# A change to a kernel

A Trainium2 kernel in raw Bass. Each change is traced through the code before it is run; then its result is given, and at the end why.

## The inputs

From the reference program:

~~~python
D_MODEL = 1024
BATCH = 1
SEQ = 256
DEPTH = 1
D_MIX = D_MODEL
ATTN_WIDTH = D_MIX // 2
CONV_WIDTH = D_MIX - ATTN_WIDTH
N_HEADS = 8
HEAD_DIM = ATTN_WIDTH // N_HEADS
CONV_KERNEL = 31
MOBA_BLOCK = 256
MOBA_TOPK = 3
Q_CHUNK = 64
ROPE_THETA = 10000.0
D_FF = -(-8 * D_MODEL // (3 * 256)) * 256
EPS = 1e-6
D_IN = 3 * ATTN_WIDTH + 2 * CONV_WIDTH
DEPTH_2 = 2
CHUNK = 64
HEAD_DIM_2 = 64
D_FF_2 = 2816
Q_BLOCK = 128
DSA_Q_BLOCK = 32
A_HEADS = D_MODEL // (4 * HEAD_DIM_2)
A_VDIM = 2 * HEAD_DIM_2
B_HEADS = D_MODEL // (2 * HEAD_DIM_2)
IDX_HEADS = 8
IDX_DIM = 32
TOPK_MAX = 256
C_HEADS = D_MODEL // HEAD_DIM_2
C_LEFT_CHUNKS = 8
MAX_REL = 256
REL_TABLE = MAX_REL + CHUNK
MIX_WIDTH = A_HEADS * A_VDIM + B_HEADS * HEAD_DIM_2
EVEN_SIZES = (2 * A_HEADS * HEAD_DIM_2, 2 * A_HEADS * HEAD_DIM_2, A_HEADS * A_VDIM,
              B_HEADS * HEAD_DIM_2, B_HEADS * HEAD_DIM_2, B_HEADS * HEAD_DIM_2,
              IDX_HEADS * IDX_DIM, IDX_DIM, IDX_HEADS)
def setup_inputs(seed=0):
    out = dict(first_inputs(seed))
    for name, value in second_inputs(seed + 1).items():
        if name != "x":
            out[name + "_2"] = value
    return out
def setup_inputs(seed=0):
    import zlib
    import numpy as np
    out = dict(_drawn_inputs(seed))
    spreads = {}
    factors = {'q_norm_g': 7.378,
     'k_norm_g': 6.8,
     'even_subln_2': 64.0,
     'odd_rel_bias_2': 4.661,
     'glu_b': 2.872,
     'conv_ln_g': 3.061,
     'norm2_g': 3.788,
     'norm_g_2': 3.266}
    for name, (base, spread) in spreads.items():
        noise = np.random.default_rng([zlib.crc32(name.encode()), seed]).standard_normal(out[name].shape)
        drawn = base * np.exp(spread * noise) if base else spread * noise
        out[name] = __import__('jax').numpy.asarray(drawn.astype(out[name].dtype))
    for name, factor in factors.items():
        out[name] = (out[name] * factor).astype(out[name].dtype)
    return out
~~~

## The kernel

This version passes the check below. Parts that the changes do not touch are left out, as marked.

~~~python
import math
from contextlib import ExitStack
import numpy as np
import concourse.bass as bass
from concourse import mybir
F32 = mybir.dt.float32
F32R = mybir.dt.float32r
ALU = mybir.AluOpType
ACT = mybir.ActivationFunctionType
AX = mybir.AxisListType
P = 128
S = 256
T = S // P
D = 1024
KT = D // P
# ... lines 16 to 21 stand in the diff
SLOTS = 6
LEAD = SLOTS - 1
TAPS = 31
# ... lines 25 to 30 left out
def host_tables():
    def rope(dim):
# ... lines 33 to 46 left out
def build(nc, a, out, phases):
    stack = ExitStack()
    with stack:
        def sb(name, shape, dt=F32):
            return stack.enter_context(nc.sbuf_tensor(name, shape, dt))
        def sem(name):
            return stack.enter_context(nc.semaphore(name))
        raw = sb("raw", [P, RAWS, UNIT])
        w_hi = sb("w_hi", [P, SLOTS, UNIT], F32R)
        w_lo = sb("w_lo", [P, SLOTS, UNIT], F32R)
        x_sb = sb("x_sb", [P, T, D])
        t_both = sb("t_both", [P, KT, 2, S], F32R)
        t_hi, t_lo = t_both[:, :, 0, :], t_both[:, :, 1, :]
# ... lines 60 to 67 left out
        rope = sb("rope", [P, T, 192])
# ... lines 69 to 74 left out
        psum = stack.enter_context(nc.psum_tensor("psum", [P, 8, 512], F32))
        bank = [psum[:, i, :] for i in range(8)]
        def wv(at, *shape):
            n = int(np.prod(shape))
            v = ws[:, at:at + n]
            if len(shape) == 1:
                return v
            names = "abcd"[:len(shape)]
            return v.rearrange(f"p ({' '.join(names)}) -> p {' '.join(names)}",
                               **{c: s for c, s in zip(names, shape)})
# ... lines 85 to 107 left out
        for ph in phases:
            if ph["kind"] != "mix":
                continue
            if ph["which"] == "first":
# ... lines 112 to 125 left out
                val = lambda i: (w, 2 * HW + UC * i, UC, ("v", v[:, :, UC * i:UC * (i + 1)]))
# ... lines 127 to 129 left out
            elif ph["which"] == "even":
                bq, bk, aq, ak = (wv(2560 + 1024 * i, 4, S) for i in range(4))
                av, bv = wv(6656, T, HW), wv(7680, T, HW)
                iq, ik = wv(8704, 2, S), wv(9216, S)
# ... lines 134 to 138 left out
                V["L"] = attention_plan(
                    16, lambda h: heads64((aq, bq)[h // 8], h % 8), lambda h: heads64((ak, bk)[h // 8], h % 8),
                    lambda h, kt: (av[:, kt, 128 * (h // 2):128 * (h // 2) + 128] if h < 8
                                   else bv[:, kt, 64 * h - 512:64 * h - 512 + wide4(h)]),
# ... lines 143 to 145 left out
                                  else table_mask(sel[:, 0:128], sel[:, 128:384]))(h, t), h0)
                V["L"].update(qz=(wv(2304, S), wv(9872, S)), q2=lambda h: (aq, bq)[h // 8][:, h % 8 // 2, :],
                              k2=lambda h: (ak, bk)[h // 8][:, h % 8 // 2, :], z0=0)
# ... lines 149 to 161 stand in the diff
                bias = wv(8448, 4, 256)
                V = dict(bias=bias, q=q, k=k, o=[wv(2304 + 512 * g, T, 256) for g in range(4)])
                def reversed_bias(h, t):
                    n = P * (t + 1)
                    b = bias[:, h % 4, 0:n]
                    return bass.AP(b.tensor, b.offset + n - 1, [list(b.ap[0]), [-1, n]])
                V["L"] = attention_plan(16, lambda h: heads64(q, h), lambda h: heads64(k, h),
                                        lambda h, kt: v[:, kt, 64 * h:64 * h + wide4(h)],
                                        lambda h, t: bank[6 + h // 4 % 2][:, 256 * t + 64 * (h % 4):256 * t + 64 * (h % 4) + wide4(h)],
                                        reversed_bias, h0, bias=True)
# ... lines 172 to 178 stand in the diff
        raw_in = [sem(f"raw_in{i}") for i in range(RAWS)]
        half_in = sem("half_in")
        half_hi = sem("half_hi")
# ... lines 182 to 193 left out
        spread_ok = sem("spread_ok")
        halves_out = sem("halves_out")
        diff_ok = sem("diff_ok")
# ... lines 197 to 202 stand in the diff
        x_ready = sem("x_ready")
        sq_done = sem("sq_done")
        ms_ready = sem("ms_ready")
# ... lines 206 to 226 left out
        bank_free = [sem(f"bank_free{i}") for i in range(4)]
        roped = sem("roped")
        rope_T = sem("rope_T")
        rope_kept = sem("rope_kept")
# ... lines 231 to 256 left out
        idx_added = sem("idx_added")
        bias_in = [sem(f"bias_in{i}") for i in range(4)]
        bias_set = sem("bias_set")
# ... lines 260 to 265 stand in the diff
        for ph in phases:
            ph["n0"] = n_units
            if ph["kind"] == "ffn":
                ph["f"] = n_ffn
                n_ffn += 1
# ... lines 271 to 283 stand in the diff
            ph["after"] = n_units
            ph["lo0"] = n_lo
            if ph.get("take") in ("add", "post"):
                ph["x0"] = n_x
                n_x += 2 * T
            n_lo += {"edge": 2 * T * (ph.get("g") is not None), "ffn": 0, "mix": 4}[ph["kind"]]
            n_rstd += {"edge": T * (ph.get("take") == "post") + T * (ph.get("g") is not None), "ffn": 0,
# ... lines 291 to 293 left out
        for ph, following in zip(phases, phases[1:]):
# ... lines 295 to 300 left out
        GLU_B, DW_B, LN_G, LN_B = 0, 8, 12, 16
        PARTS = CHUNKS + 1
        WIDE = CHUNKS - 3
        def col_src(w, c0, nc_=UC):
            return w.rearrange("(k p) n -> p k n", p=P)[:, :, bass.ds(c0, nc_)]
        def row_src(w, r0):
            return w[bass.ds(r0, UC), :].rearrange("(r p) n -> p r n", p=P)
        def raw_view(n, w, by_rows=False):
            v = raw[:, n % RAWS, 0:KT * w]
            return v.rearrange("p (r n) -> p r n", r=2) if by_rows else v.rearrange("p (k n) -> p k n", k=KT)
# ... lines 311 to 316 stand in the diff
            g, kind, c = i // 4, i % 2, i % 4 // 2
            return ph["n0"] + 4 + 2 * g + kind, 2 * (g % 2) + kind, g, kind, c
        ACT_CT, ACT_PE, DVE_PE = 1, 3, 2
        SINGLES = 11
# ... lines 321 to 327 left out
        def _(sp):
            def load(n, src, width=UC, by_rows=False, turn=0):
                if n >= RAWS:
                    sp.wait_ge(lo_done, n - RAWS + 1 + SLOTS * turn)
                sp.dma_start(raw_view(n, width, by_rows), src).then_inc(raw_in[n % RAWS], 16)
            for t in range(T):
                sp.dma_start(x_sb[:, t, :], a["x"][0, t * P:(t + 1) * P, :]).then_inc(x_in[t], 16)
            for ph in phases:
                n = ph["n0"]
                if ph["kind"] == "mix":
                    for w, c0, width, _ in ph["units"]:
                        if n == 0:
                            src = col_src(w, c0)
                            sp.dma_start(raw_view(0, UC)[:, 0:KT // 2, :], src[:, 0:KT // 2, :]).then_inc(half_in, 16)
                            sp.dma_start(raw_view(0, UC)[:, KT // 2:KT, :], src[:, KT // 2:KT, :]).then_inc(raw_in[0], 16)
# ... lines 343 to 348 left out
                elif ph["kind"] == "ffn":
                    load(n, col_src(ph["wg"], 0))
                    load(n + 1, col_src(ph["wu"], 0))
                    with sp.Fori(0, CHUNKS // 2) as i:
                        for j in range(2):
                            m = n + 2 + 3 * j
                            c0 = i * (2 * UC) + (1 + j) * UC
# ... lines 356 to 361 left out
        def _(act):
# ... lines 363 to 366 left out
            cur = [0]
# ... lines 368 to 373 left out
            def split_to(n):
                while cur[0] < min(n, N_UNITS):
                    split_hi(cur[0], widths.get(cur[0], UC))
                    cur[0] += 1
# ... lines 378 to 456 left out
            def ffn(ph):
                n0, c0 = ph["n0"], PARTS * ph["f"]
# ... lines 459 to 479 left out
                def last_silu(t):
# ... lines 481 to 484 left out
                    ts = slice(t * UC, (t + 1) * UC)
                    nc.scalar.activation(f_s[:, 0, ts], bank[4 + t][:, 0:UC], ACT.Silu).then_inc(silu_done, 1)
# ... lines 487 to 510 left out
                last_hi(1)
            def keep_rope(role, b):
                r = nx(rope_T) - 1
# ... lines 514 to 524 stand in the diff
            def keep_pt(L, h):
                act.wait_ge(pt_done, L["h0"] + h + 1)
                if h >= 2:
# ... lines 528 to 537 left out
            def mix_first(ph):
                V, n0, units = ph["views"], ph["n0"], ph["units"]
                L = V["L"]
                made = [0]
                def gate(j):
                    act.wait_ge(unit_used, n0 + j + 1)
                    b, i = ph["bank"][j], units[j][3][1]
                    for c in range(2):
                        ct = 2 * i + c
                        ins = nc.scalar.activation(V["sig"][:, ct, :], bank[b][:, c * S:(c + 1) * S], ACT.Sigmoid,
                                                   bias=p_col[:, GLU_B + 4 + ct:GLU_B + 5 + ct])
                    ins.then_inc(bank_free[b], 1)
                def taps(n):
                    for tap in range(made[0], made[0] + n):
                        for i, ct in enumerate((ACT_CT, ACT_PE)):
                            at = tap - i * SINGLES
                            if at < 0:
                                continue
                            src, w = V["hpad"][:, ct, at:at + S], tap_col[:, 4 * at + ct:4 * at + ct + 1]
                            if at == 0:
                                act.wait_ge(bank_free[1], ph["left"][1 + 2 * i])
                                ins = nc.scalar.activation(V["acc"][:, ct, :], src, ACT.Identity, scale=w, bias=p_col[:, DW_B + ct:DW_B + ct + 1])
                            else:
                                if tap > 2 and i == 0:
                                    act.wait_ge(tap_added, tap - 2)
                                ins = nc.scalar.activation(V["product"][:, tap % 2, i, :], src, ACT.Copy, scale=w)
# ... lines 564 to 738 left out
            def group_hi(g, b):
# ... lines 740 to 742 left out
                else:
                    nc.scalar.activation(t_hi[:, 2 * g:2 * g + 2, :], bank[b].rearrange("p (a s) -> p a s", a=2), ACT.Copy).then_inc(t_hi_ok, 1)
            def mix_odd(ph):
# ... lines 746 to 754 stand in the diff
                        act.wait_ge(unit_used, n + 1)
                    else:
                        act.wait_ge(first_half_done, 2 * g + kind + 1)
                    nc.scalar.activation(V["qk"[kind]][:, 2 * g + c, :], bank[b][:, c * S:(c + 1) * S], ACT.Copy,
# ... lines 759 to 776 left out
            act.dma_start(g_line, phases[0]["g"].unsqueeze(0)).then_inc(line_in, 16)
# ... lines 778 to 788 left out
        def _(pool):
# ... lines 790 to 823 left out
            for ph in phases:
# ... lines 825 to 836 left out
                elif ph["kind"] == "mix" and ph["which"] == "first":
# ... lines 838 to 852 left out
                    def build(n):
                        cols = tap_col.rearrange("p (k c) -> p k c", c=4)
                        for p in range(built[0], built[0] + n):
# ... lines 856 to 858 left out
                            shape = [P, hi - lo, P]
# ... lines 860 to 886 left out
                elif ph["kind"] == "mix" and ph["which"] == "even":
                    V, L, r0 = ph["views"], ph["views"]["L"], ph["r0"]
                    pool.wait_ge(rope_kept, r0 + 2)
                    for j in range(2, 4):
# ... lines 891 to 897 stand in the diff
                        if h == 12:
                            inv_root(st[:, 36:40])
                        if h == 13:
                            pool.wait_ge(rope_T, r0 + 10)
                            next_rows(True)
                elif ph["kind"] == "mix":
# ... lines 904 to 906 left out
                    for h in range(18):
# ... lines 908 to 915 left out
                        for half in range(2):
                            n = 256 - 64 * (1 - half)
                            pool.dma_start(bias[64 * half:64 * half + 64, h % 4, 256 - n:256],
                                           bass.AP(row.tensor, row.offset, [[1, 64], [1, n]])).then_inc(bias_in[h % 4], 16)
        @block.tensor
        def _(pe):
# ... lines 922 to 925 left out
            def three(o, lh, ll, rh, rl, start, stop):
                nc.tensor.matmul(o, lh, rh, start=start, stop=False)
                nc.tensor.matmul(o, lh, rl, start=False, stop=False)
                return nc.tensor.matmul(o, ll, rh, start=False, stop=stop)
# ... lines 930 to 954 left out
            def low_weights_last(out, ts, wh, wl):
                for k in range(KT):
                    tile_ready(0, k)
                    nc.tensor.matmul(out, t_hi[:, k, ts], wh(k), start=k == 0, stop=False)
                    nc.tensor.matmul(out, t_lo[:, k, ts], wh(k), start=False, stop=False)
                return lambda: [nc.tensor.matmul(out, t_hi[:, k, ts], wl(k), start=False, stop=k == KT - 1) for k in range(KT)]
            def first_tile_pair(n, b):
                pe.wait_ge(hi_done, n + 2)
                finish = low_weights_last(bank[b][:, :], slice(0, P), lambda k: pair_cols(w_hi, n, k), lambda k: pair_cols(w_lo, n, k))
                pe.wait_ge(lo_done, n + 2)
                finish()
            def first_tile(n, b, at):
                pe.wait_ge(hi_done, n + 1)
                wh, wl = w_cols(n)
                finish = low_weights_last(bank[b][:, at:at + UC], slice(0, P), lambda k: wh[:, k, :], lambda k: wl[:, k, :])
                pe.wait_ge(lo_done, n + 1)
                finish()
            def by_tokens_tile(n, b, t, width=UC, at=None):
                pe.wait_ge(lo_done, n + 1)
                wh, wl = w_cols(n, width)
                ts = slice(t * P, (t + 1) * P)
                at = t * UC if at is None else at
                for k in range(KT):
                    tile_ready(t, k)
                    mm = three(bank[b][:, at:at + width], t_hi[:, k, ts], t_lo[:, k, ts], wh[:, k, :], wl[:, k, :], k == 0, k == KT - 1)
                return mm
            def by_channels_wide(n, b, turn=0):
                pe.wait_ge(lo_done, n + 1 + turn * SLOTS)
                wh, wl = w_cols(n)
                for c in range(2):
                    o, cs = bank[b + c], slice(c * P, (c + 1) * P)
                    for k in range(KT):
                        mm = nc.tensor.matmul(o[:, :], wh[:, k, cs], t_both[:, k, :, :].rearrange("p a s -> p (a s)"),
                                              start=k == 0, stop=k == KT - 1)
                        if k == 0:
# ... lines 990 to 1009 stand in the diff
                for h in range(2):
                    for r in range(2):
                        mm = three(bank[2 * t + h][:, :], lh(r, t), ll(r, t), wh[:, r, h * 512:(h + 1) * 512],
                                   wl[:, r, h * 512:(h + 1) * 512], False, r == 1)
                    mm.then_inc(unit_used if h else last_half, 1)
            def by_rows(n, lh, ll, first=False, last=False, turn=0, tiles=range(T), rs=range(2)):
                pe.wait_ge(lo_done, n + 1 + turn * SLOTS)
# ... lines 1017 to 1024 left out
                elif T - 1 in tiles:
                    mm.then_inc(unit_used, 1)
                elif last:
                    mm.then_inc(summed0, 1)
            def edge(ph):
# ... lines 1030 to 1051 left out
            def turn_x(ph, t):
                if ph["g"] is None:
                    return
                for k in range(KT):
                    if k % 4 == 0:
                        pe.wait_ge(xn_ready, nx(xn_ready))
                    mm = nc.tensor.transpose(bank[ph["xb"][t] + k // 4][:, (k % 4) * P:(k % 4 + 1) * P],
                                             xn[:, t, k * P:(k + 1) * P], ident[:, :])
                    if k % 4 == 3:
                        mm.then_inc(x_T, 1)
            def ffn(ph):
                n0, c0 = ph["n0"], PARTS * ph["f"]
# ... lines 1064 to 1096 left out
                by_tokens_pair(n0, 5, 1).then_inc(unit_used, 2)
                by_tokens_pair(n0 + 2, 7, 1, lambda: turn_f(0, 0)).then_inc(unit_used, 2)
# ... lines 1099 to 1110 left out
                for t in range(T):
                    by_tokens_pair(n0 + 3 * last - 1, 4 + t, t).then_inc(unit_used if t else half_used, 2 if t else 1)
# ... lines 1113 to 1115 left out
                    if t:
                        turn_x(ph["next"], 0)
                    down(n0 + 3 * last + 2, last, last + t, last=True, tiles=(t,), halves=t and ph["next"]["g"] is None)
            def turn_rope(V, role, b):
                r = nx(roped) - 1
                pe.wait_ge(roped, r + 1)
                for p in range(1 if role[0] == "tail" else 2):
                    for t in range(T):
# ... lines 1124 to 1144 stand in the diff
                q, k = L["q"](h), L["k"](h)
                if "qz" in L:
                    pe.wait_ge(qz_ok, L["z0"] + h + 1)
# ... lines 1148 to 1170 left out
            def group_rows(ph, lo0, u, t, rs=range(2)):
# ... lines 1172 to 1175 left out
                else:
                    part = lambda f: lambda r, t: f[:, 2 * u + r, t * P:(t + 1) * P]
                    hi, lo = part(t_hi), part(t_lo)
                by_rows(ph["n0"] + len(ph["units"]) + u, hi, lo, first=u == 0, last=u == 3, tiles=(t,), rs=rs)
            def mix_even(ph):
                V, n0, r0 = ph["views"], ph["n0"], ph["r0"]
                L, units, left = V["L"], ph["units"], ph["left"]
                lo0 = seen[id(t_lo_ok)]
                def tile(u, t):
# ... lines 1185 to 1193 stand in the diff
                        pe.wait_ge(rope_kept, r0 + r - 1)
                    if r == 9:
                        pe.wait_ge(t_lo_ok, lo0 + 1)
                    turn_rope(V, units[u][3], rope_bank(r))
                def index(h):
                    if h == 0:
                        pe.wait_ge(rope_kept, r0 + 2)
                    if h < 4:
                        pe.wait_ge(ikz_first if h < 2 else ikz_ok, h % 2 + 1)
                    if h >= 2:
                        pe.wait_ge(idx_relu, h - 1)
                    q, k = V["iq"][:, h // 4, :], V["ikz"][:, h % 4, :]
                    o = bank[4 + h % 2]
                    nc.tensor.matmul(o[:, 0:128], q[:, 0:128], k[:, 0:128], start=True, stop=True)
                    nc.tensor.matmul(o[:, 128:384], q[:, 128:256], k, start=True, stop=True).then_inc(idx_done, 1)
                def scores(h):
                    if h == 0:
                        pe.wait_ge(idx_relu, 8)
                    if h % 4 == 0:
                        pe.wait_ge(rope_kept, r0 + 4 + h // 2)
# ... lines 1214 to 1216 left out
                def values(h):
                    if h % 4 == 0:
                        u = (4, 7, 10, 13)[h // 4]
                        pe.wait_ge(bank_free[ph["bank"][u]], left[u])
# ... lines 1221 to 1223 left out
                        pe.wait_ge(halves_out, 2)
                    if h == 12:
                        pe.wait_ge(t_lo_ok, lo0 + 2)
# ... lines 1227 to 1233 stand in the diff
                    tile(4 + i // 2, i % 2)
                    if i in turned_after:
                        turned(turned_after[i])
                    if i < 4:
                        index(2 * i)
                        index(2 * i + 1)
# ... lines 1240 to 1249 left out
                for u in (12, 13):
                    pe.wait_ge(bank_free[ph["bank"][u]], left[u])
# ... lines 1252 to 1265 left out
                pe.wait_ge(rope_kept, r0 + 10)
# ... lines 1267 to 1278 left out
                turn_x(ph["next"], 0)
                rows(3, 1, (1,))
                nx(t_lo_ok, 4)
# ... lines 1282 to 1288 stand in the diff
                    pe.wait_ge(lo_done, n + 1)
# ... lines 1290 to 1296 stand in the diff
                    for k in range(KT):
                        mm = three(bank[b][:, c * S:(c + 1) * S], wh[:, k, c * P:(c + 1) * P], wl[:, k, c * P:(c + 1) * P],
                                   t_hi[:, k, :], t_lo[:, k, :], k == 0, k == KT - 1)
                    mm.then_inc(unit_used if c else first_half_done, 1)
# ... lines 1301 to 1349 left out
            def mix_first(ph):
                V, n0, left = ph["views"], ph["n0"], ph["left"]
                L, units = V["L"], ph["units"]
# ... lines 1353 to 1368 left out
                def turned(u):
                    r = seen.get(id(roped), 0)
                    if r >= 1:
                        pe.wait_ge(rope_kept, r)
                    turn_rope(V, units[u][3], 7)
# ... lines 1374 to 1451 left out
        def _(dve):
# ... lines 1453 to 1457 left out
            def step(ins):
                steps[0] += 1
                ins.then_inc(dve_step, 1)
                return steps[0]
            def link(ins):
                dve.wait_ge(dve_step, step(ins))
            cur = [0]
            def split_lo(n, width=UC, turn=0):
                dve.wait_ge(hi_done, n + 1 + turn * SLOTS)
                w = KT * width
                nc.vector.tensor_tensor(w_lo[:, n % SLOTS, 0:w], raw[:, n % RAWS, 0:w], w_hi[:, n % SLOTS, 0:w].bitcast(F32),
                                        ALU.subtract).then_inc(lo_done, 1)
            def split_to(n):
# ... lines 1471 to 1477 stand in the diff
                if take == "post" and t == 0:
                    dve.wait_ge(grow_in, nx(grow_in, 16))
                ending = t and ph["g"] is None
                if t == 0:
                    dve.wait_ge(summed0, seen[id(summed0)])
                elif not ending:
                    dve.wait_ge(unit_used, ph["after"])
# ... lines 1485 to 1488 left out
                if take == "add":
                    for h in range(2):
                        hv = slice(h * 512, (h + 1) * 512)
                        nc.vector.tensor_tensor(x_sb[:, t, hv], bank[2 * t + h], x_sb[:, t, hv], ALU.add).then_inc(x_ready, 1)
                    nx(x_ready, 2)
                elif take == "post":
# ... lines 1495 to 1498 left out
                    dve.wait_ge(sq_done, nx(sq_done))
                    nc.vector.tensor_scalar(st[:, 8 + t:9 + t], st[:, 4 + 2 * t:5 + 2 * t], st[:, 5 + 2 * t:6 + 2 * t], EPS,
# ... lines 1501 to 1506 stand in the diff
                        hv = slice(h * 512, (h + 1) * 512)
                        nc.vector.scalar_tensor_tensor(out=x_sb[:, t, hv], in0=yg[:, t, hv], scalar=st[:, 8 + t:9 + t],
                                                       in1=x_sb[:, t, hv], op0=ALU.mult, op1=ALU.add).then_inc(x_ready, 1)
                    nx(x_ready, 2)
                if between:
                    between()
# ... lines 1513 to 1528 left out
            def edge_turned(ph, t):
                if ph["g"] is None:
                    return
                for half in range(2):
                    dve.wait_ge(t_hi_ok, nx(t_hi_ok))
                    ks, ts = slice(4 * half, 4 * half + 4), slice(t * P, (t + 1) * P)
                    nc.vector.tensor_tensor(t_lo[:, ks, ts], bank[ph["xb"][t] + half].rearrange("p (k s) -> p k s", k=4),
                                            t_hi[:, ks, ts].bitcast(F32), ALU.subtract).then_inc(t_lo_ok, 1)
            def input_edge(ph):
# ... lines 1538 to 1545 left out
                def turned(t, half):
                    dve.wait_ge(t_hi_ok, 2 * t + half + 1)
                    ks, ts = slice(4 * half, 4 * half + 4), slice(t * P, (t + 1) * P)
                    nc.vector.tensor_tensor(t_lo[:, ks, ts], bank[ph["xb"][t] + half].rearrange("p (k s) -> p k s", k=4),
                                            t_hi[:, ks, ts].bitcast(F32), ALU.subtract).then_inc(t_lo_ok, 1)
# ... lines 1551 to 1563 left out
                nc.vector.tensor_tensor(w_lo[:, 0, h], raw[:, 0, h], w_hi[:, 0, h].bitcast(F32), ALU.subtract).then_inc(half_lo, 1)
# ... lines 1565 to 1568 left out
            def edge(ph):
                if ph["take"] == "input":
                    input_edge(ph)
                    dve.wait_ge(half_lo, 1)
                    dve.wait_ge(hi_done, 1)
                    h = slice(UNIT // 2, UNIT)
                    nc.vector.tensor_tensor(w_lo[:, 0, h], raw[:, 0, h], w_hi[:, 0, h].bitcast(F32), ALU.subtract).then_inc(lo_done, 1)
# ... lines 1576 to 1578 left out
                if not ph["early"]:
                    edge_x(ph, 0)
                edge_turned(ph, 0)
                if ph["take"] == "add" and not ph["early"]:
                    split_to(ph["after"] + 2)
                    edge_x(ph, 1, lambda: split_to(ph["after"] + 3))
                    split_to(ph["after"] + 4)
# ... lines 1586 to 1591 stand in the diff
                edge_turned(ph, 1)
            def ffn(ph):
                n0, c0 = ph["n0"], PARTS * ph["f"]
                def chunk(c, turn=0):
# ... lines 1596 to 1604 left out
                    dve.wait_ge(silu_done, c0 + c + 1 + turn * 2)
# ... lines 1606 to 1608 left out
                    dve.wait_ge(prodhi_done, c0 + c + 1 + turn * 2)
                    nc.vector.tensor_tensor(f_lo[:, b, :], f_p[:, b, :], f_hi[:, b, :].bitcast(F32), ALU.subtract)\
                        .then_inc(prodlo_done, 1)
                def last_prod(t):
                    dve.wait_ge(silu_done, c0 + CHUNKS + t)
                    ts = slice(t * UC, (t + 1) * UC)
                    nc.vector.tensor_tensor(f_p[:, 0, ts], bank[4 + t][:, UC:2 * UC], f_s[:, 0, ts], ALU.mult).then_inc(prod_done, 1)
                def last_lo(t):
                    dve.wait_ge(prodhi_done, c0 + CHUNKS + t)
                    nc.vector.tensor_tensor(tile_of(f_lo[:, 0, :], t), bank[4 + t][:, 0:S].rearrange("p (c s) -> p c s", c=2),
                                            tile_of(f_hi[:, 0, :], t).bitcast(F32), ALU.subtract).then_inc(prodlo_done, 1)
# ... lines 1620 to 1624 left out
                def first_lo(c):
                    dve.wait_ge(prodhi_done, c0 + 1 + c)
                    nc.vector.tensor_tensor(f_lo[:, c, :], bank[4 + 2 * c][:, :], f_hi[:, c, :].bitcast(F32), ALU.subtract).then_inc(prodlo_done, 1)
# ... lines 1628 to 1644 left out
                edge_x(ph["next"], 0, late=lambda: last_prod(1))
                last_lo(1)
                split_to(n0 + 3 * CHUNKS + 3)
            def rope_parts(ph, j, tab):
                _, _, width, role = ph["units"][j]
                dim = role[1]
# ... lines 1651 to 1666 stand in the diff
                nc.vector.tensor_tensor(s_[:, :, :, hd:dim], x[:, :, :, 0:hd], sin[:, :, :, hd:dim], ALU.mult)\
                    .then_inc(bank_free[b], 1)
                dve.wait_ge(bank_free[b], ph["left"][j])
                return r, c_, s_, qr[:, r % 2, :, :].rearrange("p t (h d) -> p t h d", d=dim)
            def rope_unit(ph, j, tab):
                role = ph["units"][j][3]
                r, c_, s_, dst = rope_parts(ph, j, tab)
                if r >= 2:
                    dve.wait_ge(rope_T, r - 1)
                if role[0] == "tail":
                    four = [P, T, 4, role[1]]
                    nc.vector.tensor_tensor(dst[:, :, 0:4, :], c_.broadcast_to(four), s_.broadcast_to(four), ALU.add).then_inc(roped, 1)
                else:
                    nc.vector.tensor_tensor(dst, c_, s_, ALU.add).then_inc(roped, 1)
            def maxima(L, h):
# ... lines 1682 to 1686 left out
                for t, (lo, hi) in enumerate(((0, 128), (128, 384))):
                    c = 2 * h + t
                    ins = nc.vector.tensor_tensor_reduce(
                        out=s_buf[:, h % 2, lo:hi], in0=bank[4][:, lo:hi], in1=L["mask"](h, t), scale=-L["scale"],
                        scalar=3e38, op0=ALU.add, op1=ALU.min, accum_out=L["nmax"][:, c:c + 1])
                ins.then_inc(nmax_ok, 1)
# ... lines 1693 to 1697 left out
            def mix_first(ph):
# ... lines 1699 to 1701 left out
                at, last, parts = [0], {}, {}
                def taps(n):
                    for tap, ct in DVE_TAPS[at[0]:at[0] + n]:
                        src, w = V["hpad"][:, ct, tap:tap + S], tap_col[:, 4 * tap + ct:4 * tap + ct + 1]
                        acc = bank[2][:, ct // 2 * S:(ct // 2 + 1) * S]
                        final = (tap + 1, ct) not in DVE_TAPS
                        if tap == 0:
                            ins = nc.vector.tensor_scalar(acc, src, w, p_col[:, DW_B + ct:DW_B + ct + 1], ALU.mult, ALU.add)
                        else:
                            dve.wait_ge(dve_step, last[ct])
                            ins = nc.vector.scalar_tensor_tensor(out=V["acc"][:, ct, :] if final else acc, in0=src, scalar=w, in1=acc,
# ... lines 1713 to 1718 left out
                def glu(j):
# ... lines 1720 to 1722 left out
                    for c in range(2):
                        ct = 2 * i + c
                        ins = nc.vector.scalar_tensor_tensor(
# ... lines 1726 to 1826 left out
            def take_eight(V):
                for t, (lo, hi) in enumerate(tiles):
                    ins = nc.vector.max(out=st[:, 144 + 8 * t:152 + 8 * t], in_=V["sel"][:, lo:hi])
                link(ins)
                for t, (lo, hi) in enumerate(tiles):
                    ins = nc.vector.match_replace(out=V["sel"][:, lo:hi], in_to_replace=st[:, 144 + 8 * t:152 + 8 * t],
                                                  in_values=V["sel"][:, lo:hi], imm_value=TAKEN)
                link(ins)
            def group_out(L, g, o, b):
                rs = inverse_sums(L, 4 * g, 4 * g + 4).rearrange("p (h t) -> p t h", t=T)
                nc.vector.tensor_tensor(o.rearrange("p t (h d) -> p t h d", d=64), bank[b].rearrange("p (t h d) -> p t h d", t=T, d=64),
                                        rs.unsqueeze(3).broadcast_to([P, T, 4, 64]), ALU.mult).then_inc(o_ready, 1)
            def group_lo(g, b):
                dve.wait_ge(t_hi_ok, nx(t_hi_ok))
                if g < 2:
                    nc.vector.tensor_tensor(f_lo[:, g, :], bank[b][:, :], f_hi[:, g, :].bitcast(F32), ALU.subtract).then_inc(t_lo_ok, 1)
                else:
                    ks = slice(2 * g, 2 * g + 2)
                    nc.vector.tensor_tensor(t_lo[:, ks, :], bank[b].rearrange("p (a s) -> p a s", a=2), t_hi[:, ks, :].bitcast(F32),
                                            ALU.subtract).then_inc(t_lo_ok, 1)
            def mix_even(ph):
                V, n0 = ph["views"], ph["n0"]
                L = V["L"]
# ... lines 1850 to 1857 stand in the diff
                def halves(g):
                    rs = inverse_sums(L, 4 * g, 4 * g + 4).rearrange("p (q c t) -> p q c t", c=2, t=T)
                    link(nc.vector.tensor_scalar(rs[:, :, 1, :], rs[:, :, 1, :], st[:, 24:25], None, ALU.mult))
                    for c in range(2):
                        ins = nc.vector.tensor_tensor(
# ... lines 1863 to 1865 left out
                    ins.then_inc(halves_out, 1)
                def difference(g):
                    dve.wait_ge(halves_out, g + 1)
                    nc.vector.tensor_tensor(V["oa"][g], V["oa"][g], V["oa1"][g], ALU.subtract).then_inc(diff_ok, 1)
# ... lines 1870 to 1873 left out
                def head_scale(g):
# ... lines 1875 to 1878 left out
                    nc.vector.tensor_tensor(oa[g], oa[g], subln[:, :].unsqueeze(1).broadcast_to([P, 4, P]), ALU.mult).then_inc(o_ready, 1)
# ... lines 1880 to 1904 left out
                take(1)
                maxima(L, 3)
# ... lines 1907 to 1912 stand in the diff
                rope_of(8)
                take(1)
                maxima(L, 7)
# ... lines 1916 to 1928 stand in the diff
                maxima(L, 9)
                rope_of(11)
# ... lines 1931 to 1975 left out
            def setup():
# ... lines 1977 to 1980 left out
                for i in range(2):
                    ins = nc.vector.tensor_tensor_reduce(out=f_s[:, i, 0:64], in0=lam_in[:, 128 * i:128 * i + 64],
# ... lines 1983 to 1985 left out
                for i in range(2):
# ... lines 1987 to 1989 left out
                    ins = nc.vector.tensor_tensor(qk_rope[:, i, :, 96:128], rope[:, :, 96:128], g[:, :, 0:32], ALU.mult)
# ... lines 1991 to 2009 left out
    def edge(take, g, row=None, scale=None):
# ... lines 2011 to 2035 left out
~~~

## The check

Each version is built for the chip and then run in the instruction-level simulator with its race detector on. The run must end, and the outputs must be finite and agree with the reference within bounds. A version can fail by a data race, a semaphore race, a deadlock, NaN or inf, wrong values, a read of memory that it has not written, or a refusal by the build. The simulator fills memory that was never written with NaN and refuses most reads of bytes that still belong to an earlier tile.

## Change 1, to the kernel above

~~~diff
--- before.py
+++ after.py
@@ -16,6 +16,7 @@
 FF = 2816
 UC = 256
 UNIT = KT * UC
+IC = (UC + 40) // 2
 CHUNKS = FF // UC
 HW = 512
 RAWS = 3
@@ -149,13 +150,16 @@
                 h0 += 16
                 w = a["even_w_in_2"][0]
                 at = 3 * HW
-                turned = lambda c0, dst, i: (w, c0 + UC * i, UC, ("rope", 64, dst[:, 2 * i:2 * i + 2, :], None))
-                val = lambda c0, dst, i: (w, c0 + UC * i, UC, ("v", dst[:, :, UC * i:UC * (i + 1)]))
-                ph["units"] = [(w, 6 * HW, UC, ("rope", 32, iq, None)), (w, 6 * HW + UC, 40, ("tail", 32, ik, None)),
-                               turned(0, aq, 0), turned(HW, ak, 0), val(2 * HW, av, 0), turned(0, aq, 1), turned(HW, ak, 1), val(2 * HW, av, 1),
-                               turned(at, bq, 0), turned(at + HW, bk, 0), val(at + 2 * HW, bv, 0),
-                               turned(at, bq, 1), turned(at + HW, bk, 1), val(at + 2 * HW, bv, 1)]
-                ph["bank"] = [0, 1, 2, 3] + [j % 2 for j in range(10)]
+                b_qk, a_qk = (wv(2560 + 2048 * i, 2, 4, S) for i in range(2))
+                def turned(c0, qk, i):
+                    tile_rows = lambda t: qk[:, :, 2 * i:2 * i + 2, t * P:(t + 1) * P].rearrange("p u c s -> p c u s")
+                    return [(w, c0 + HW * t + UC * i, UC, ("rope", 64, tile_rows(t), t)) for t in range(T)]
+                val = lambda c0, dst, i: [(w, c0 + UC * i, UC, ("v", dst[:, :, UC * i:UC * (i + 1)]))]
+                ph["units"] = ([(w, 6 * HW, IC, ("rope", 32, iq, None)), (w, 6 * HW + IC, IC, ("tail", 32, ik, None))]
+                               + turned(0, a_qk, 0) + val(2 * HW, av, 0) + turned(0, a_qk, 1) + val(2 * HW, av, 1)
+                               + turned(at, b_qk, 0) + val(at + 2 * HW, bv, 0) + turned(at, b_qk, 1) + val(at + 2 * HW, bv, 1))
+                ph["bank"] = [1, 1, 0, 3] + [j % 2 for j in range(10)]
+                ph["pairs"] = [2, 5, 8, 11]
                 ph["w_out"] = a["even_w_out_2"][0]
             else:
                 q, k, v = wv(2304, 8, S), wv(4352, 8, S), wv(6400, T, D)
@@ -172,7 +176,10 @@
                 V["L"].update(qz=(wv(9472, S), wv(9728, S)), q2=lambda h, q=q: q[:, h // 2, :], k2=lambda h, k=k: k[:, h // 2, :], z0=16)
                 h0 += 16
                 w = a["odd_w_in_2"][0]
-                ph["units"] = ([(w, 2 * D + UC * i, UC, ("v", v[:, :, UC * i:UC * (i + 1)])) for i in range(4)]
+                ph["bank"] = [0, 2, 1, 3]
+                ph["pairs"] = [0, 2]
+                ph["units"] = ([(w, 2 * D + UC * i, UC, ("v", v[:, i % 2, HW * (i // 2):HW * (i // 2 + 1)].rearrange("p (a s) -> p a s", a=2)))
+                                for i in range(4)]
                                + [(w, D * kind + UC * i, UC, ("c",)) for i in range(4) for kind in range(2)])
                 ph["w_out"] = a["odd_w_out_2"][0]
             ph["views"] = V
@@ -197,6 +204,7 @@
         hi_done = sem("hi_done")
         lo_done = sem("lo_done")
         unit_used = sem("unit_used")
+        pair_half = sem("pair_half")
         consts_set = sem("consts_set")
         params_T = sem("params_T")
         params_ok = sem("params_ok")
@@ -260,6 +268,7 @@
         lam_sum = sem("lam_sum")
         lam_exp = sem("lam_exp")
         out_done = sem("out_done")
+        n_pairs = 0
         n_units = n_ffn = n_rope = n_rstd = n_lo = n_x = 0
         widths = {}
         uses = [0] * 4
@@ -271,13 +280,15 @@
                 n_units += 3 * CHUNKS
             elif ph["kind"] == "mix":
                 ph["r0"] = n_rope
+                ph["half_at"] = {j: n_pairs + i + 1 for i, j in enumerate(ph.get("pairs", []))}
+                n_pairs += len(ph["half_at"])
                 n_rope += sum(u[3][0] in ("rope", "tail") for u in ph["units"])
                 ph["left"] = []
                 for j, u in enumerate(ph["units"]):
                     widths[n_units + j] = u[2]
                     if ph["which"] == "odd" and j >= 4:
                         continue
-                    b = ph.setdefault("bank", [j % 4 for j in range(12)])[j]
+                    b = ph["bank"][j]
                     uses[b] += 1
                     ph["left"].append(uses[b])
                 n_units += len(ph["units"]) + 4
@@ -311,6 +322,8 @@
         def halves_of(b):
             v = psum[:, b:b + 2, :]
             return v[:, :, 0:S], v[:, :, S:2 * S]
+        def item_done(ph, j):
+            return (pair_half, ph["half_at"][j]) if j in ph["half_at"] else (unit_used, ph["n0"] + j + 1)
         def rope_bank(r):
             return 6 + r % 2 if r < 4 else 2 + r % 2
         def half_of(ph, i):
@@ -514,11 +527,13 @@
                 act.wait_ge(rope_T, r + 1)
                 n = S if role[0] == "tail" else 2 * S
                 src = bank[b][:, 0:n]
-                if role[0] != "tail":
+                if role[3] is not None and role[1] == 64 and len(role[2].shape) == 4:
+                    src = src.rearrange("p (c u s) -> p c u s", c=2, u=2)
+                elif role[0] != "tail":
                     src = src.rearrange("p (a s) -> p a s", a=2)
                 nc.scalar.activation(role[2], src, ACT.Copy).then_inc(rope_kept, 1)
             def keep_unit(ph, j):
-                act.wait_ge(unit_used, ph["n0"] + j + 1)
+                act.wait_ge(*item_done(ph, j))
                 b = ph["bank"][j]
                 nc.scalar.activation(ph["units"][j][3][1], bank[b][:, :].rearrange("p (a s) -> p a s", a=2), ACT.Copy)\
                     .then_inc(bank_free[b], 1)
@@ -746,9 +761,13 @@
                 V, n0 = ph["views"], ph["n0"]
                 L = V["L"]
                 split_to(n0 + 6)
-                for j in range(4):
-                    keep_unit(ph, j)
-                    split_to(n0 + 7 + j)
+                keep_unit(ph, 0)
+                keep_unit(ph, 2)
+                split_to(n0 + 7)
+                keep_unit(ph, 1)
+                split_to(n0 + 8)
+                keep_unit(ph, 3)
+                split_to(n0 + 10)
                 for i in range(16):
                     n, b, g, kind, c = half_of(ph, i)
                     if c:
@@ -891,7 +910,7 @@
                         nc.gpsimd.tensor_scalar(V["ikz"][:, j, :], V["ik"], st[:, 56 + j:57 + j], None, ALU.mult).then_inc(ikz_ok, 1)
                     for h in range(16):
                         if h % 4 == 0:
-                            pool.wait_ge(rope_kept, r0 + 3 + h // 2)
+                            pool.wait_ge(rope_kept, r0 + 4 + h // 2)
                         pad(L, h)
                         if h == 9:
                             inv_root(st[:, 32:36])
@@ -990,20 +1009,26 @@
                             for j in range(KT):
                                 nc.tensor.matmul(o[:, 0:S], wl[:, j, cs], t_hi[:, j, :], start=False, stop=False)
                 mm.then_inc(unit_used, 1)
-            def pair_cols(w, n, k):
+            def pair_cols(w, n, k, width=UC):
                 a, b = n % SLOTS, (n + 1) % SLOTS
-                v = w[:, a, k * UC:(k + 1) * UC]
-                return bass.AP(v.tensor, v.offset, [list(v.ap[0]), [(b - a) * UNIT, 2], [1, UC]])
-            def by_tokens_pair(n, b, t, between=None):
+                v = w[:, a, k * width:(k + 1) * width]
+                return bass.AP(v.tensor, v.offset, [list(v.ap[0]), [(b - a) * UNIT, 2], [1, width]])
+            def by_tokens_pair(n, b, t, between=None, width=UC, ks=range(KT)):
                 pe.wait_ge(lo_done, n + 2)
                 ts = slice(t * P, (t + 1) * P)
-                for k in range(KT):
+                for k in ks:
                     tile_ready(t, k)
                     if between and k == KT // 2:
                         between()
-                    mm = three(bank[b][:, :], t_hi[:, k, ts], t_lo[:, k, ts], pair_cols(w_hi, n, k), pair_cols(w_lo, n, k),
-                               k == 0, k == KT - 1)
+                    mm = three(bank[b][:, 0:2 * width], t_hi[:, k, ts], t_lo[:, k, ts], pair_cols(w_hi, n, k, width),
+                               pair_cols(w_lo, n, k, width), k == 0, k == KT - 1)
                 return mm
+            def first_pair_turning(n, b, turns):
+                pe.wait_ge(hi_done, n + 2)
+                finish = low_weights_last(bank[b][:, :], slice(0, P), lambda k: pair_cols(w_hi, n, k), lambda k: pair_cols(w_lo, n, k))
+                turns()
+                pe.wait_ge(lo_done, n + 2)
+                return finish()[-1]
             def by_halves(n, lh, ll, t):
                 pe.wait_ge(lo_done, n + 1)
                 wh, wl = [w[:, n % SLOTS, :].rearrange("p (r n) -> p r n", r=2) for w in (w_hi, w_lo)]
@@ -1124,21 +1149,17 @@
                         mm = nc.tensor.transpose(bank[b][:, p * S + t * P:p * S + (t + 1) * P],
                                                  V["qr"][:, r % 2, t, p * P:(p + 1) * P], ident[:, :])
                 mm.then_inc(rope_T, 1)
-            def first_four(ph, then={}):
+            def first_four(ph, b0, b1, width=UC, then=None):
                 n0 = ph["n0"]
                 for j in range(4):
-                    if ph["left"][j] > 1:
-                        pe.wait_ge(bank_free[j], ph["left"][j] - 1)
-                for j in range(4):
-                    if j == 2:
-                        pe.wait_ge(x_ready, ph["edge"]["x0"] + 3)
-                    if j == 3:
-                        turn_x(ph["edge"], 1)
-                    by_tokens_tile(n0 + j, j, 0, ph["units"][j][2])
-                for j in range(4):
-                    by_tokens_tile(n0 + j, j, 1, ph["units"][j][2]).then_inc(unit_used, 1)
-                    if j in then:
-                        then[j]()
+                    if ph["left"][j] > ph["bank"][0:j + 1].count(ph["bank"][j]):
+                        pe.wait_ge(bank_free[ph["bank"][j]], ph["left"][j] - ph["bank"][0:j + 1].count(ph["bank"][j]))
+                mm = by_tokens_pair(n0, b0[0], 0, width=width)
+                if width == UC:
+                    mm.then_inc(pair_half, 1)
+                first_pair_turning(n0 + 2, b1[0], lambda: turn_x(ph["edge"], 1)).then_inc(pair_half, 1)
+                by_tokens_pair(n0, b0[1], 1, width=width).then_inc(unit_used, 2)
+                by_tokens_pair(n0 + 2, b1[1], 1, then).then_inc(unit_used, 2)
             def head_scores(L, h):
                 if h:
                     pe.wait_ge(nmax_ok, L["h0"] + h)
@@ -1185,9 +1206,13 @@
                     b = ph["bank"][u]
                     if t == 0:
                         pe.wait_ge(bank_free[b], left[u] - 1)
-                    mm = by_tokens_tile(n0 + u, b, t)
+                    first = [v for v in (u, u - 1) if v in ph["pairs"]]
+                    if first:
+                        mm = by_tokens_pair(n0 + first[0], b, u - first[0], ks=range(4 * t, 4 * t + 4))
+                    else:
+                        mm = by_tokens_tile(n0 + u, b, t)
                     if t:
-                        mm.then_inc(unit_used, 1)
+                        mm.then_inc(*((pair_half, 1) if u in ph["pairs"] else (unit_used, 2 if first else 1)))
                 def turned(u):
                     r = seen.get(id(roped), 0) - r0
                     if r >= 2:
@@ -1227,7 +1252,8 @@
                     head_values(L, h)
                 def rows(u, t, rs=range(2)):
                     group_rows(ph, lo0, u, t, rs)
-                first_four(ph, {2: lambda: turned(0), 3: lambda: turned(1)})
+                first_four(ph, (1, 2), (0, 3), IC, lambda: turned(0))
+                turned(1)
                 turned_after = {0: 2, 1: 3, 5: 5, 7: 6, 11: 8, 13: 9, 17: 11, 18: 12}
                 begun = {**{4 + h: h for h in range(8)}, **{7 + h: h for h in range(8, 13)}}
                 for i in range(20):
@@ -1282,7 +1308,7 @@
             def mix_odd(ph):
                 V, n0 = ph["views"], ph["n0"]
                 L = V["L"]
-                first_four(ph)
+                first_four(ph, (0, 2), (1, 3))
                 lo0 = seen[id(t_lo_ok)]
                 def half(i):
                     n, b, g, kind, c = half_of(ph, i)
@@ -1290,7 +1316,7 @@
                     if c:
                         pe.wait_ge(qk_kept, 4 * g + kind + 1)
                     elif g < 2:
-                        pe.wait_ge(bank_free[b], ph["left"][b])
+                        pe.wait_ge(bank_free[b], ph["left"][ph["bank"].index(b)])
                     else:
                         pe.wait_ge(qk_kept, 4 * (g - 2) + 3 + kind)
                     wh, wl = w_cols(n)
@@ -1471,7 +1497,15 @@
                 while cur[0] < min(n, N_UNITS):
                     split_lo(cur[0], widths.get(cur[0], UC))
                     cur[0] += 1
-            def edge_x(ph, t, between=None, late=None):
+            def split_pieces(n, pieces):
+                for i in pieces:
+                    dve.wait_ge(hi_done, n + 1)
+                    at = slice(i * UNIT // 4, (i + 1) * UNIT // 4)
+                    ins = nc.vector.tensor_tensor(w_lo[:, n % SLOTS, at], raw[:, n % RAWS, at], w_hi[:, n % SLOTS, at].bitcast(F32), ALU.subtract)
+                if i == 3:
+                    ins.then_inc(lo_done, 1)
+                    cur[0] = n + 1
+            def edge_x(ph, t, between=None, late=None, early=None):
                 take = ph["take"]
                 if t == 0:
                     nx(summed0)
@@ -1501,6 +1535,8 @@
                                             ALU.add, ALU.add).then_inc(ms_ready, 1)
                     if ending:
                         post_gain(1)
+                    if early:
+                        early()
                     dve.wait_ge(rstd_ready, nx(rstd_ready))
                     dve.wait_ge(yg_done, nx(yg_done, 2))
                     for h in range(2):
@@ -1586,6 +1622,11 @@
                 elif ph["take"] == "post" and not ph["early"]:
                     edge_x(ph, 1, lambda: split_to(cur[0] + 1))
                     split_to(ph["after"] + 4)
+                elif ph["take"] == "post" and ph["g"] is not None:
+                    n = ph["after"] + 3
+                    split_to(n)
+                    some = lambda *pieces: lambda: split_pieces(n, pieces)
+                    edge_x(ph, 1, early=some(0), between=some(1, 2), late=some(3))
                 else:
                     split_to(ph["after"] + 3)
                     edge_x(ph, 1, lambda: split_to(ph["after"] + 4))
@@ -1651,16 +1692,18 @@
                 r = nx(roped) - 1
                 if r:
                     dve.wait_ge(roped, r)
-                w = dim if role[0] == "tail" else width
+                w = dim if role[0] == "tail" else UC
                 H, hd = w // dim, dim // 2
                 b, (t1, t2, qr) = ph["bank"][j], (ph["views"][n] for n in ("t1", "t2", "qr"))
-                x = bank[b][:, :].rearrange("p (t w) -> p t w", t=T)[:, :, 0:w].rearrange("p t (h d) -> p t h d", d=dim)
+                both = psum[:, b:b + T, 0:2 * IC] if width == IC else bank[b][:, :].rearrange("p (t w) -> p t w", t=T)
+                at = UC if role[0] == "tail" else 0
+                x = both[:, :, at:at + w].rearrange("p t (h d) -> p t h d", d=dim)
                 cos = tab[:, :, 0:dim].unsqueeze(2).broadcast_to([P, T, H, dim])
                 sin = tab[:, :, dim:2 * dim].unsqueeze(2).broadcast_to([P, T, H, dim])
                 c_ = t1[:, 0:T * w].rearrange("p (t h d) -> p t h d", t=T, h=H)
                 s_ = t2[:, 0:T * w].rearrange("p (t h d) -> p t h d", t=T, h=H)
                 if role[0] == "tail":
-                    iw = bank[b][:, :].rearrange("p (t w) -> p t w", t=T)[:, :, dim:dim + 8]
+                    iw = both[:, :, at + dim:at + dim + 8]
                     nc.vector.tensor_scalar(ph["views"]["iw"], iw, 1.0 / 16, None, ALU.mult)
                 nc.vector.tensor_tensor(c_, x, cos, ALU.mult)
                 nc.vector.tensor_tensor(s_[:, :, :, 0:hd], x[:, :, :, hd:dim], sin[:, :, :, 0:hd], ALU.mult)
@@ -1850,8 +1893,9 @@
                 oa = [v.rearrange("p t (q d) -> p (t q) d", d=P) for v in V["oa"]]
                 def rope_of(u):
                     role = ph["units"][u][3]
-                    dve.wait_ge(unit_used, n0 + u + 1)
-                    rope_unit(ph, u, rope[:, :, 0:128] if role[1] == 64 else rope[:, :, 128:192])
+                    dve.wait_ge(*item_done(ph, u))
+                    one = lambda t: rope[:, t, 0:128].unsqueeze(1).broadcast_to([P, 2, 128])
+                    rope_unit(ph, u, rope[:, :, 128:192] if role[1] == 32 else one(role[3]))
                 def take(n):
                     for _ in range(n):
                         take_eight(V)
@@ -1907,6 +1951,7 @@
                 take(2)
                 maxima(L, 4)
                 split_to(n0 + 11)
+                take(1)
                 maxima(L, 5)
                 halves(0)
                 maxima(L, 6)
@@ -1916,13 +1961,13 @@
                 difference(0)
                 rope_of(9)
                 split_to(n0 + 12)
-                take(2)
+                split_to(n0 + 13)
                 halves(1)
                 head_norm(0)
+                take(1)
                 sel = V["sel"]
                 link(nc.vector.tensor_scalar(sel, sel, TAKEN / 2, -NEG, ALU.is_le, ALU.mult))
                 link(nc.vector.tensor_scalar(sel, sel, NEG, None, ALU.add))
-                split_to(n0 + 13)
                 head_scale(0)
                 maxima(L, 8)
                 difference(1)
~~~

### Trace

1. The hunks, in order.
 - `IC = 148` is added.
 - Even units are rebuilt: index columns become two units of 148, q/k are paired per token tile, `bank=[1,1,0,3,...]`, `pairs=[2,5,8,11]`.
 - Odd gets `bank=[0,2,1,3]`, `pairs=[0,2]` and per-tile V destinations.
 - Semaphore `pair_half`, counts `half_at` and `item_done` are new; the default for `bank` is dropped.
 - ACT: `keep_rope` source view, `keep_unit` wait, and the order of keeps in `mix_odd`.
 - Pool: `rope_kept` wait goes from 3 to 4.
 - PE: `pair_cols`, `by_tokens_pair`, `first_pair_turning`, `first_four`, `tile`, the calls, and the odd `bank_free` index.
 - DVE: `split_pieces`, `edge_x(early=)`, `rope_parts` views, `rope_of` tables, and moved `take` and `split_to`.

2. Columns and views. Units 0 and 1 cover 6*HW+0..147 and +148..295, together 256 iq + 32 ik + 8 iw. The pair writes `bank[b][:, 0:296]`, tile 0 in bank 1 and tile 1 in bank 2. `both = psum[:, 1:3, 0:296]` then gives iq at 0:256, ik at 256:288, iw at 288:296. The PSUM page of the Trainium skill bounds one matmul output by one bank; 296 fp32 fit. `pair_cols` steps k by 148, matching `KT * width` in `split_lo` and `raw_view`.

3. q/k layout. `b_qk` sits at 2560 and `a_qk` at 4608, each [2,4,256]. The kept names are bq 2560, bk 3584, aq 4608, ak 5632, so u=0 is q and u=1 is k. Unit 2 loads q columns and unit 3 loads k columns 512 later. Item 2 is tile 0 as [q 256 | k 256] in bank 0; item 3 is tile 1 in bank 3. `rope_parts` reads its old t axis as u, and `one(role[3])` broadcasts the table row of one tile. `turn_rope` writes `p*S + t*P`, that is (c u s); `keep_rope` reads `p (c u s)` into a p c u s destination. The shapes agree.

4. Does a consumer take half a pair? Scores wait `rope_kept >= r0+4+h//2`: h=0 needs ropes 0..3, which are iq, tail and both tiles; h=4 needs 6, h=12 needs 10. Pool now uses the same count, which matters because one count earlier only one tile would be present. This closes.

5. `pair_half` values. Even: the first pair has width 148 and skips the increment, pair 2 increments once, and in `tile` u=5, 8, 11 increment at t=1. That is four, against `half_at` values in the same order. Odd: two increments for units 0 and 2. `unit_used` goes to n0+2, n0+4 in `first_four`, then +1 for u=4, 0 for u=5, +2 for u=6 (n0+7), +1 for 7, and so on to n0+14. All `pair_half` increments come from PE in issue order. The total per phase is unchanged.

6. `tile` by hand: u=5 gives `first=[5]`, tile 0, k 0..3 then 4..7; u=6 gives `first=[5]`, tile 1; u=7 finds neither 7 nor 6 and stays a single. The start flag is only at k=0, the stop only at k=7, and the interleaved transposes and scores target other banks.

7. Removed wait: `pe.wait_ge(x_ready, x0+3)`. Is bank 2 or 3 overwritten while the edge still reads it? Banks 0 and 1 belong to tile 0 of x, and tile 0's `tile_ready` follows their reads. Banks 2 and 3 are first written by `by_tokens_pair(n0, b0[1], 1)`, after `turn_x(ph["edge"], 1)` has waited on `xn_ready` and after `tile_ready(1, k)`. A normalised row needs both halves of x_sb, hence both bank reads. Closed.

8. Bank 2 has no `bank_free` count in even. Its next writer is rope r=4 through `rope_bank`, gated by `roped >= r+1`. DVE issues ropes 0 and 1, the readers, earlier and waits on their `bank_free[1]` counts. `left` for units 0 and 1 is uses+1 and uses+2, and `first_four` subtracts `count`, so both wait for the older uses only. Unit 5 in bank 1 waits `left[5]-1`, that is, both index ropes.

9. Dropped `setdefault`: does "first" set its own bank? ACT waits `bank_free[1]` on `left[1+2*i]`, so units 1 and 3 share bank 1, which the old default j%4 could not give. The branch must set `bank`; its line is left out.

10. Odd: unit 0 copies bank 0 to `v[:,0,0:512]`, unit 1 copies bank 2 to `v[:,1,0:512]`, units 2 and 3 the upper halves. PE reuse reads `left[bank.index(b)]`, the right unit. ACT keeps 0, 2, then splits to n0+7, which needs only unit n0 used; n0+2 is reached without those keeps. No cycle.

11. `split_pieces`: four ranges of 512 cover 2048; unit after+3 has width 256. `lo_done` rises only with piece 3. VectorE is strict FIFO by the Trainium skill's TensorE page, though that speaks of the queue; the increment sits on the last of same-engine writes, as `maxima` does. `split_pieces` waits `hi_done` sooner than the former `between`; ACT's edge lines are left out, so whether ACT makes that hi part before needing `x_ready` is not visible.

12. `first_pair_turning` waits `hi_done >= n0+4` before `turn_x(1)`. Formerly DVE's `between` already needed that hi part inside `edge_x(ph, 1)`; the xn lines after it are left out, but a cycle is not shown.

13. Pair tiles need `lo_done` one unit sooner: u=5 at i=2 needs n0+7, u=8 at i=8 needs n0+10, u=11 at i=14 needs n0+13. For the last, DVE reaches `split_to(n0+13)` after `rope_of(9)`, whose unit ends at i=11, and after maxima 7, begun at i=11: before i=14. `halves(1)` comes later. For i=8, `split_to(n0+11)` follows `maxima(L, 4)`, whose scores begin at i=8; an earlier split to n0+10 must stand in the omitted lines. Unit n0+9 needs only slot n0+3, free since `first_four`, so it can.

14. Takes: two removed, one before maxima 5 and one after `head_norm(0)`; the total is equal and both precede the mask rewrite of `sel`. `turned(0)` inside the last pair waits for rope 0, which needs `unit_used` n0+1, already issued.

15. The forecast is a pass. The riskiest new access is the write of bank 2 without its own free count, closed by `tile_ready(1, k)` behind `turn_x`. The remaining doubt is a hang from the earlier hi/lo needs in steps 11 and 13, where deciding lines are omitted.

Verdict before the run: it passes the check (chance of passing: 77 in 100).

### Result

The version passed the check. It also gave the right result on a Trainium2 chip.

## Why change 1 passed

A near version deadlocked:

~~~text
DeadlockException: Deadlock detected!
simulate(): machine quiescent with 6 timeline(s) still parked — deadlock:
  The program has branches, so an instruction said to be still to come may never run.
  Core 0: DVE is stuck at I-10417 (TensorTensor, kernel.py:1504): hi_done (Sem123) is 213 and must be >= 217. Everything found on this core that adds to it has run; ACT I-2025 (Activation, kernel.py:386) is the last in program order.
  Core 0: PE is stuck at I-10436 (EventSemaphore, just after kernel.py:948): barrier_Pool_Activation_PE_DVE_SP_release (Sem97) is 0 and must be >= 1. PL I-10443 (EventSemaphore) would add 4, but comes 1 instruction after I-10442, where PL is stuck.
[cut]
~~~

From that version to this one:

~~~diff
--- before.py
+++ after.py
@@ -1623,5 +1623,5 @@
                     edge_x(ph, 1, lambda: split_to(cur[0] + 1))
                     split_to(ph["after"] + 4)
-                elif ph["take"] == "post":
+                elif ph["take"] == "post" and ph["g"] is not None:
                     n = ph["after"] + 3
                     split_to(n)
~~~

It holds because the last edge never enters the new branch. `split_to` clamps its target (`while cur[0] < min(n, N_UNITS)`), so asking for units past the end does nothing. The new `split_pieces` has no such clamp: it executes `dve.wait_ge(hi_done, n + 1)` for whatever n it is given. With `n = ph["after"] + 3`, four further units, `after` to `after + 3`, must exist after the edge. The closing post edge, whose `g` is None, has none.

`elif ph["take"] == "post" and ph["g"] is not None:` sends that edge to the `else`, whose only splits are the clamped `split_to(ph["after"] + 3)` and `split_to(ph["after"] + 4)`.

The near version lacks that test, and its message fits exactly. DVE is stuck on a TensorTensor with `hi_done` at 213 and 217 needed. So n = 216 and `after` = 213, with every ACT increment already run. Unit 216 is never loaded or split. PE waits at a barrier for Pool, which is itself stuck; the rest of the message is cut. The rule comes from the code and the message: a wait must not exceed the increments that the program issues.

The trace in hindsight. The forecast was right, but the trace never tested the guard that decides it. Step 11 came nearest: it checked the four 512-wide pieces and left the order against ACT open, without asking whether unit `after+3` exists or noticing that `split_pieces` lacks the `N_UNITS` clamp.

Step 7 is false in "Banks 2 and 3 are first written by `by_tokens_pair(n0, b0[1], 1)`". That call writes bank 2; bank 3 is written by `by_tokens_pair(n0 + 2, b1[1], 1, then)`. Its conclusion survives, since both follow `turn_x`.

Steps 9, 11, 12 and 13 rested on left-out lines; 13 guessed an earlier split to n0+10. The pass settles these doubts for the simulated run: no hang arises there. The chip run gave the right result too.

To carry over. When a helper that clamps its unit index is replaced by one that waits directly, run the last phase by hand and compare the awaited semaphore value with the total that the program ever adds.
